# A change to a kernel

A Trainium2 kernel in raw Bass. Each change is traced through the code before it is run; then its result is given, and at the end why.

## The inputs

From the reference program:

~~~python
D_MODEL = 1024
BATCH = 1
SEQ = 256
DEPTH = 1
D_MIX = D_MODEL
D_A = D_MIX // 2
D_B = D_MIX - D_A
HEAD_CH = 64
N_HEADS_A = D_A // HEAD_CH
N_HEADS_B = D_B // HEAD_CH
CONV_A_WIDTH = 3
CONV_B_WIDTH = 31
D_IN = 3 * D_A + 2 * D_B
N_GROUPS = 4
EXPERTS_PER_GROUP = 8
N_EXPERTS = N_GROUPS * EXPERTS_PER_GROUP
TOP_K_IN_GROUP = 2
D_EXPERT = D_MODEL // 2
EPS = 1e-6
DEPTH_2 = 2
GRID_W = 64
Q_BLOCK = 128
ROPE_THETA = 10000.0
GQA_HEADS = 8
GQA_KV_HEADS = 2
GQA_GROUP = GQA_HEADS // GQA_KV_HEADS
GQA_HEAD_DIM = 64
GQA_WIDTH = GQA_HEADS * GQA_HEAD_DIM
GQA_KV_WIDTH = GQA_KV_HEADS * GQA_HEAD_DIM
MLA_HEADS = 8
MLA_Q_RANK = 256
MLA_KV_RANK = 128
MLA_NOPE_DIM = 64
MLA_ROPE_DIM = 32
MLA_V_DIM = 64
MLA_QK_DIM = MLA_NOPE_DIM + MLA_ROPE_DIM
MLA_WIDTH = MLA_HEADS * MLA_V_DIM
MIX_WIDTH = GQA_WIDTH + MLA_WIDTH
IN_SIZES = (GQA_WIDTH, GQA_KV_WIDTH, GQA_KV_WIDTH, MLA_Q_RANK, MLA_KV_RANK + MLA_ROPE_DIM)
IN_WIDTH = sum(IN_SIZES)
MEM_TOKENS = 256
MEM_HEADS = 4
def setup_inputs(seed=0):
    out = dict(first_inputs(seed))
    for name, value in second_inputs(seed + 1).items():
        if name != "x":
            out[name + "_2"] = value
    return out
def setup_inputs(seed=0):
    import zlib
    import numpy as np
    out = dict(_drawn_inputs(seed))
    spreads = {}
    factors = {'beta_a': 3.158,
     'norm_ffn_g': 2.953,
     'b_route_group': 8.0,
     'b_route_expert': 3.645,
     'gqa_q_norm_2': 6.07,
     'gqa_k_norm_2': 6.473,
     'mla_q_norm_2': 5.341,
     'mla_kv_norm_2': 3.224,
     'out_norm_gqa_2': 3.647,
     'out_norm_mla_2': 3.206,
     'ln_mem_2': 8.0,
     'ln_mem_kv_2': 8.0,
     'ln_ffn_2': 4.186,
     'ln_final_2': 2.788}
    for name, (base, spread) in spreads.items():
        noise = np.random.default_rng([zlib.crc32(name.encode()), seed]).standard_normal(out[name].shape)
        drawn = base * np.exp(spread * noise) if base else spread * noise
        out[name] = __import__('jax').numpy.asarray(drawn.astype(out[name].dtype))
    for name, factor in factors.items():
        out[name] = (out[name] * factor).astype(out[name].dtype)
    return out
~~~

## The kernel

This version passes the check below. Parts that the changes do not touch are left out, as marked.

~~~python
from contextlib import ExitStack, contextmanager
import numpy as np
import concourse.bass as bass
from concourse import mybir
F32 = mybir.dt.float32
U32 = mybir.dt.uint32
I32 = mybir.dt.int32
ALU = mybir.AluOpType
ACT = mybir.ActivationFunctionType
AX = mybir.AxisListType
P = 128
T = 256
TT = T // P
D = 1024
KD = D // P
EPS = 1e-6
BANK = 512
RING = 7
SLOT = 4096
DA = 512
CA = DA // P
TAPS_A, TAPS_B = 3, 31
PAD_A, PAD_B = TAPS_A // 2, TAPS_B // 2
GROUPS, PER_GROUP = 4, 8
E1 = GROUPS * PER_GROUP
C1 = 64
FF = 512
KF = FF // P
L2 = 2
HQ, HKV, HD = 8, 2, 64
HEADS_QK = HQ + HKV
Q_RANK, KV_RANK, NOPE, ROPE, VD = 256, 128, 64, 32, 64
QK = NOPE + ROPE
IN2 = HQ * HD + 2 * HKV * HD + Q_RANK + KV_RANK + ROPE
OFF_V = HEADS_QK * HD
OFF_QLAT = OFF_V + HKV * HD
OFF_KV = OFF_QLAT + Q_RANK
OFF_KR = OFF_KV + KV_RANK
MH, MD = 4, 128
E2 = 16
C2 = 2 * T // E2
GRID_W = 64
_COLS = {}
# ... lines 44 to 49 left out
N_CONST = _at
def shape_constants():
    c = np.zeros((P, N_CONST), np.float32)
    def put(name, value):
        a, b = _COLS[name]
        c[:, a:b] = value
# ... lines 56 to 71 left out
class Engine:
    def __init__(self, ops, sem):
        self.ops, self.sem, self.count, self.passed = ops, sem, 0, {}
    def after(self, *steps):
        for step in steps:
            if step is None:
                continue
            sem, value = step
            if self.passed.get(id(sem), 0) < value:
                self.ops.wait_ge(sem, value)
                self.passed[id(sem)] = value
    def step(self, instruction):
        instruction.then_inc(self.sem, 1)
        self.count += 1
        return (self.sem, self.count)
def build(nc, a, out):
    top = ExitStack()
    with top:
        program(nc, a, out, top)
def program(nc, a, out, top):
    def sem(name):
        return top.enter_context(nc.semaphore(name))
    def sb(name, shape, stack=top, dtype=F32):
        return stack.enter_context(nc.sbuf_tensor(name, shape, dtype))
    PE = Engine(nc.tensor, sem("pe_steps"))
    V = Engine(nc.vector, sem("vector_steps"))
    A = Engine(nc.scalar, sem("scalar_steps"))
    G = Engine(nc.gpsimd, sem("gpsimd_steps"))
    SP = Engine(nc.sync, sem("sync_steps"))
    vec, act, pool = nc.vector, nc.scalar, nc.gpsimd
    psum = top.enter_context(nc.psum_tensor("psum", [P, 8, BANK], F32))
    bank_read = [None] * 8
    bank_turn = [0]
    def next_bank():
        b = bank_turn[0] % 8
        bank_turn[0] += 1
        assert bank_read[b] != "pending", "a bank is taken whose reader isn't queued yet"
        PE.after(*(bank_read[b] or ()))
        bank_read[b] = "pending"
        return b
    def bank_free(b, *steps):
        bank_read[b] = steps
    def mm(o, lhsT, rhs, start=True, stop=True):
        return nc.tensor.matmul(o, lhsT, rhs, start=start, stop=stop)
    ring = sb("weight_ring", [P, RING, SLOT])
    ring_sems = [sem(f"slot_loaded_{i}") for i in range(RING)]
    stream = []
    def kp(w, k):
        return w.rearrange("(k p) n -> p k n", k=k)
    def pk(w, k):
        return w.rearrange("(p k) n -> p k n", k=k)
# ... lines 123 to 125 left out
    for half in range(2):
        stream.append((("w_out", half), kp(a["w_out"][0], KD)[:, :, half * 512:(half + 1) * 512]))
    def expert_stream(tag, up, gate, down, n):
        for e in range(n + 1):
            if e < n:
                stream.append(((tag, "gate", e), pk(gate[e], KD)))
                stream.append(((tag, "up", e), pk(up[e], KD)))
            if e > 0:
                stream.append(((tag, "down", e - 1), kp(down[e - 1], KF)))
    expert_stream("moe0", a["w3"][0], a["w1"][0], a["w2"][0], E1)
    for l in range(L2):
# ... lines 137 to 139 left out
        stream.append((("in", l, 2), w2in[:, :, 1024:IN2]))
        stream.append((("q_b", l), kp(a["w_q_b_2"][l], 2)))
        stream.append((("kv_b", l), kp(a["w_kv_b_2"][l], 1)))
        for half in range(2):
            stream.append((("w_o", l, half), kp(a["w_o_2"][l], KD)[:, :, half * 512:(half + 1) * 512]))
        stream.append((("mem_k", l), pk(a["w_mem_kv_2"][l], KD)[:, :, 0:512]))
        stream.append((("mem_v", l), pk(a["w_mem_kv_2"][l], KD)[:, :, 512:1024]))
        stream.append((("mem_q", l), pk(a["w_mem_q_2"][l], KD)))
        stream.append((("mem_o", l), kp(a["w_mem_o_2"][l], MH)))
        expert_stream(f"moe{l + 1}", a["w_up_2"][l], a["w_gate_2"][l], a["w_down_2"][l], E2)
    sent, taken = [0], [0]
    def send_next(released=None):
        n = sent[0]
        if n == len(stream):
            return
        sent[0] += 1
        src = stream[n][1]
        rows, cols = src.shape[1], src.shape[2]
        dst = ring[:, n % RING, 0:rows * cols].rearrange("p (k n) -> p k n", k=rows)
        SP.after(released)
        nc.sync.dma_start(dst, src).then_inc(ring_sems[n % RING], 16)
    def take(name):
        n = taken[0]
        taken[0] += 1
        assert stream[n][0] == name, (stream[n][0], name)
        rows, cols = stream[n][1].shape[1:]
        PE.after((ring_sems[n % RING], 16 * (n // RING + 1)))
        return ring[:, n % RING, 0:rows * cols].rearrange("p (k n) -> p k n", k=rows)
    def release(step):
        send_next(step)
    const = sb("shape_constants", [P, N_CONST])
    x = sb("residual", [P, TT, D])
    D_GAINS = ["norm_mix_g", "norm_ffn_g", "ln_mix_2", "ln_mem_2", "ln_mem_kv_2", "ln_ffn_2"]
    gain_rows = [(n, l) for n in D_GAINS for l in range(a[n].shape[0])]
    gains = sb("width_gains", [P, len(gain_rows), KD])
    ROWS = ["conv_b_bias", "ln_b_g", "ln_b_b", "beta_a", "beta_b", "conv_a_w",
            "out_norm_gqa_2", "out_norm_mla_2", "mla_q_norm_2", "mla_kv_norm_2"]
    row_at, n_rows = {}, 0
    for n in ROWS:
        row_at[n] = n_rows
        n_rows += int(np.prod(a[n].shape)) // P
    channel = sb("channel_vectors", [P, n_rows])
    taps_b = sb("taps_b", [P, TAPS_B * CA])
    route_w = sb("route_weights", [P, KD, GROUPS + E1])
    router2 = sb("router_weights", [P, L2, KD, E2])
    route_bias = sb("route_bias", [P, GROUPS + E1])
    qk_gain = sb("qk_gain", [P, L2, 2, HD])
    minus_half = sb("minus_half", [P, 16])
    eps_col = sb("eps_column", [P, 1])
    xr = sb("normed_rows", [P, TT, KD, P])
    hT = sb("normed_columns", [P, KD, T])
    def leave_bank(on_scalar, b, ready, copies):
        eng = A if on_scalar else V
        eng.after(ready)
        for dst, src, g in copies:
            if on_scalar:
                last = act.activation(dst, src, ACT.Copy, **({} if g is None else {"scale": g}))
            elif g is None:
                last = vec.tensor_copy(dst, src)
            else:
                last = vec.tensor_scalar(dst, src, g, None, ALU.mult)
        step = eng.step(last)
        bank_free(b, step)
        return step
    stats = sb("norm_stats", [P, 3, TT])
    junk = sb("squares", [P, TT, D])
    s_x, s_const, s_gain, s_rows, s_small = (sem(n) for n in (
        "x_loaded", "constants_loaded", "gains_loaded", "rows_loaded", "small_loaded"))
    act.dma_start(x[:, :, :], a["x"][0].rearrange("(t p) d -> p t d", p=P)).then_inc(s_x, 16)
    act.dma_start(const[:, :], a["constants"]).then_inc(s_const, 16)
    for i, (n, l) in enumerate(gain_rows):
        act.dma_start(gains[:, i, :], a[n][l].rearrange("(p k) -> p k", k=KD)).then_inc(s_gain, 16)
    gains_in = (s_gain, 16 * len(gain_rows))
    for _ in range(RING):
        send_next()
    first = ExitStack()
    rows_in = sb("rows_in", [n_rows, P], first)
    taps_in = sb("taps_in", [TAPS_B * CA, P], first)
# ... lines 218 to 223 left out
    small = 0
    def small_load(dst, src):
        nonlocal small
        pool.dma_start(dst, src).then_inc(s_small, 16)
        small += 16
    small_load(route_w[:, :, 0:GROUPS], pk(a["w_route_group"][0], KD))
# ... lines 230 to 237 left out
    def cst(name):
        lo, hi = _COLS[name]
        return const[:, lo:hi]
    ident, ones, headones, before, iota = (cst(n) for n in ("ident", "ones", "headones", "before", "iota"))
# ... lines 242 to 244 left out
    for eng in (PE, V):
# ... lines 246 to 255 left out
    for eng in (V, A):
        eng.after(channel_in, gains_in, eps_set)
    def ch(name, i, n=1):
        return channel[:, row_at[name] + i:row_at[name] + i + n]
    def power(dst, src, n, ready):
        G.after(ready)
        return G.step(pool.tensor_tensor(dst, src, minus_half[:, 0:n], ALU.pow))
    def rms_rows(src, ready, width=D):
        V.after(ready)
        s0 = V.step(vec.tensor_tensor_reduce(junk[:, 0, 0:width], src[:, 0, :], src[:, 0, :], 1.0, 0.0,
                                             ALU.mult, ALU.add, stats[:, 0, 0:1]))
        A.after(ready)
        s1 = A.step(act.activation(junk[:, 1, 0:width], src[:, 1, :], ACT.Square,
                                   accum_out=stats[:, 0, 1:2]))
        V.after(s0, s1)
        m = V.step(vec.tensor_scalar(stats[:, 1, :], stats[:, 0, :], 1.0 / width, EPS, ALU.mult, ALU.add))
        return power(stats[:, 2, :], stats[:, 1, :], TT, m)
    def norm_columns(src, ready, gain, rows, columns, rows_free=()):
        r = rms_rows(src, ready)
        V.after(r, *rows_free)
        A.after(r, *rows_free)
        by_tile = [src[:, t, :].rearrange("p (q k) -> p k q", k=KD) for t in range(TT)]
        scaled = (V.step(vec.tensor_scalar(rows[:, 0], by_tile[0], stats[:, 2, 0:1], None, ALU.mult)),
                  A.step(act.activation(rows[:, 1], by_tile[1], ACT.Copy, scale=stats[:, 2, 1:2])))
        PE.after(*scaled)
        done = []
        for k2 in range(0, KD, 2):
            b = next_bank()
            for k in (k2, k2 + 1):
                for t in range(TT):
                    o = (k - k2) * T + t * P
                    last = nc.tensor.transpose(psum[:, b, o:o + P], rows[:, t, k, :], ident)
            done.append(leave_bank((k2 // 2) % 2, b, PE.step(last),
                                   [(columns[:, k, :], psum[:, b, (k - k2) * T:(k - k2 + 1) * T],
                                     gains[:, gain, k:k + 1]) for k in (k2, k2 + 1)]))
        return done[-2:]
    def add_product(lhs, n_k, take_half, ready):
        PE.after(*ready)
        for half in range(2):
# ... lines 295 to 310 left out
    gate = sb("gate_or_c", [P, CA, T], first)
# ... lines 312 to 321 left out
    def project_part(part):
        w = take(("w_in", part))
        got = []
        for c2 in range(0, CA, 2):
            b = next_bank()
            for c in (c2, c2 + 1):
                for k in range(KD):
                    last = mm(psum[:, b, (c - c2) * T:(c - c2 + 1) * T], w[:, k, c * P:(c + 1) * P],
                              hT[:, k, :], k == 0, k == KD - 1)
            got.append((b, PE.step(last)))
        release(got[-1][1])
        return got
    def two(t, c2):
        return t[:, c2:c2 + 2, :]
    def bank2(b):
        return psum[:, b, :].rearrange("p (c t) -> p c t", c=2)
# ... lines 338 to 351 left out
    part_b = project_part(1)
    def taps(dst, src, n, weight, bias):
        acc = [None] * CA
        for j in range(n):
# ... lines 356 to 370 left out
    for i in range(2):
# ... lines 372 to 377 left out
        bank_free(part_in[i][0], va)
    def column_sum(lhsT, src, n, ready, bank=None):
        PE.after(*ready)
        b = next_bank()
        for c in range(n):
            last = mm(psum[:, b, 0:T], lhsT, src[:, c, :], c == 0, c == n - 1)
        return b, PE.step(last)
# ... lines 385 to 398 left out
    squared = A.step(act.activation(sq[:, CA:, :], yb, ACT.Square))
    b, summed = column_sum(ones, sq[:, CA:, :], CA, [squared])
    A.after(summed)
    root = A.step(act.activation(rstd[:, :], psum[:, b, 0:T], ACT.Sqrt, scale=1.0 / DA, bias=eps_col[:, :]))
    bank_free(b, root)
    V.after(root)
    inv = V.step(vec.reciprocal(rstd[:, :], rstd[:, :]))
    V.after(inv)
    normed = V.step(vec.tensor_tensor(yb, yb, rstd[:, :].unsqueeze(1).to_broadcast([P, CA, T]), ALU.mult))
    A.after(normed)
    for c in range(CA):
        s_yb = A.step(act.activation(y[:, CA + c, :], y[:, CA + c, :], ACT.Silu,
                                     scale=ch("ln_b_g", c), bias=ch("ln_b_b", c)))
    A.after(s_yb, ya)
    squared = A.step(act.activation(sq[:, :, :], y[:, :, :], ACT.Square))
    PE.after(squared)
    for c2 in range(0, 2 * CA, 2):
        b = next_bank()
        for c in (c2, c2 + 1):
            last = mm(psum[:, b, (c - c2) * T:(c - c2 + 1) * T], headones, sq[:, c, :])
        p = PE.step(last)
        A.after(p)
        root = A.step(act.activation(two(head_r, c2), bank2(b), ACT.Sqrt, scale=1.0 / 64, bias=eps_col[:, :]))
        bank_free(b, root)
        V.after(root)
        inv = V.step(vec.reciprocal(two(head_r, c2), two(head_r, c2)))
        V.after(inv)
        for c in (c2, c2 + 1):
            beta = ch("beta_a", c) if c < CA else ch("beta_b", c - CA)
            scaled = V.step(vec.scalar_tensor_tensor(out=y[:, c, :], in0=y[:, c, :], scalar=beta,
                                                     in1=head_r[:, c, :], op0=ALU.mult, op1=ALU.mult))
    x_ready = add_product(lambda k, t: y[:, k, t * P:(t + 1) * P], 2 * CA, lambda h: take(("w_out", h)),
                          [scaled])
    first.close()
    def slot_positions(stack, tag, E, chosen, ready):
        pos = sb(f"{tag}_positions", [P, TT, E], stack)
        off = sb(f"{tag}_not_chosen", [P, TT, E], stack)
        PE.after(ready)
        b = next_bank()
        mm(psum[:, b, 0:E], before, chosen[:, 0, :], True, True)
        mm(psum[:, b, E:2 * E], ones, chosen[:, 0, :], True, False)
        p = PE.step(mm(psum[:, b, E:2 * E], before, chosen[:, 1, :], False, True))
        V.after(ready)
        o = V.step(vec.tensor_scalar(off[:, :, :], chosen[:, :, :], -4096.0, 4096.0, ALU.mult, ALU.add))
        V.after(p, o)
        done = V.step(vec.tensor_tensor(pos[:, :, :], psum[:, b, 0:2 * E].rearrange("p (t e) -> p t e", t=TT),
                                        off[:, :, :], ALU.add))
        bank_free(b, done)
        V.after(done)
        return pos
    def experts(stack, tag, E, C, gain, pos, weight, ready):
        per = P // C
        n_groups = E // per
        pick = sb(f"{tag}_pick", [P, 2, TT, P], stack)
        share = sb(f"{tag}_share", [P, 2, TT, P], stack)
        shareT = sb(f"{tag}_shareT", [P, 2, T], stack)
        slotsT = sb(f"{tag}_slots_in", [P, 2, KD, P], stack)
        hidden = sb(f"{tag}_hidden", [P, 2, KF, C], stack)
        act_in = sb(f"{tag}_gate", [P, 2, KF, C], stack)
        yT = sb(f"{tag}_outT", [P, 2, KD, P], stack)
        y = sb(f"{tag}_out", [P, 2, D], stack)
        st = {}
        def gather(g):
            i = g % 2
            V.after(ready)
            V.after(st.get(("shareT_turn", g - 2)))
            V.after(st.get(("gathered_pe", g - 2)))
            for j in range(per):
                e = g * per + j
                for t in range(TT):
                    vec.tensor_scalar(pick[:, i, t, j * C:(j + 1) * C], iota[:, 0:C], pos[:, t, e:e + 1],
                                      None, ALU.is_equal)
                    last = vec.tensor_scalar(share[:, i, t, j * C:(j + 1) * C], iota[:, 0:C],
                                             pos[:, t, e:e + 1], weight[:, t, e:e + 1], ALU.is_equal, ALU.mult)
            built = V.step(last)
            PE.after(built)
            b = next_bank()
            for t in range(TT):
                last = nc.tensor.transpose(psum[:, b, t * P:(t + 1) * P], share[:, i, t, :], ident)
            p = PE.step(last)
            st["shareT_turn", g] = p
            A.after(p, st.get(("scattered_pe", g - 2)))
            c = A.step(act.activation(shareT[:, i, :], psum[:, b, 0:T], ACT.Copy))
            st["shareT", g] = c
            bank_free(b, c)
            V.after(st.get(("up_pe", g * per - per - 1)))
            for k4 in range(0, KD, 4):
                b = next_bank()
                for k in range(k4, k4 + 4):
                    o = (k - k4) * P
                    for t in range(TT):
                        last = mm(psum[:, b, o:o + P], xr[:, t, k, :], pick[:, i, t, :], t == 0, t == TT - 1)
                p = PE.step(last)
                V.after(p)
                e = V.step(vec.tensor_tensor(
                    slotsT[:, i, k4:k4 + 4, :], psum[:, b, :].rearrange("p (k s) -> p k s", k=4),
                    gains[:, gain, k4:k4 + 4].unsqueeze(2).to_broadcast([P, 4, P]), ALU.mult))
                bank_free(b, e)
            st["gathered_pe", g] = p
            st["slots", g] = e
        def up(e):
            g, j = divmod(e, per)
            i = g % 2
            PE.after(st["slots", g])
            b = next_bank()
            for m, name in enumerate(("gate", "up")):
                w = take((tag, name, e))
                for f in range(KF):
                    o = (m * KF + f) * C
                    for k in range(KD):
                        last = mm(psum[:, b, o:o + C], w[:, k, f * P:(f + 1) * P],
                                  slotsT[:, i, k, j * C:(j + 1) * C], k == 0, k == KD - 1)
                p = PE.step(last)
                release(p)
                if m == 0:
                    gate_done = p
            st["up_pe", e] = p
            A.after(p, st.get(("hidden", e - 2)))
            view = psum[:, b, 0:2 * KF * C].rearrange("p (m f c) -> p m f c", m=2, f=KF)
            s = A.step(act.activation(act_in[:, e % 2], view[:, 0], ACT.Silu))
            V.after(p, s, st.get(("down_pe", e - 2)))
            h = V.step(vec.tensor_tensor(hidden[:, e % 2], act_in[:, e % 2], view[:, 1], ALU.mult))
            st["hidden", e] = h
            bank_free(b, s, h)
        def down(e):
            g, j = divmod(e, per)
            i = g % 2
            PE.after(st["hidden", e])
            w = take((tag, "down", e))
            b = next_bank()
            for k in range(KD):
                for f in range(KF):
                    last = mm(psum[:, b, k * C:(k + 1) * C], w[:, f, k * P:(k + 1) * P],
                              hidden[:, e % 2, f, :], f == 0, f == KF - 1)
            p = PE.step(last)
            release(p)
            st["down_pe", e] = p
            A.after(p, st.get(("turned_pe", g - 2)))
            c = A.step(act.activation(yT[:, i, :, j * C:(j + 1) * C],
                                      psum[:, b, 0:KD * C].rearrange("p (k c) -> p k c", k=KD), ACT.Copy))
            bank_free(b, c)
            st["yT", g] = c
        def scatter(g):
            i = g % 2
            PE.after(st["yT", g])
            for k4 in range(0, KD, 4):
                b = next_bank()
                for k in range(k4, k4 + 4):
                    last = nc.tensor.transpose(psum[:, b, (k - k4) * P:(k - k4 + 1) * P], yT[:, i, k, :], ident)
                p = PE.step(last)
                A.after(p, st.get(("scattered_pe", g - 2)))
                c = A.step(act.activation(y[:, i, k4 * P:(k4 + 4) * P], psum[:, b, :], ACT.Copy))
                bank_free(b, c)
            st["turned_pe", g] = p
            PE.after(c, st["shareT", g])
            for t in range(TT):
                for half in range(2):
                    b = next_bank()
                    p = PE.step(mm(psum[:, b, :], shareT[:, i, t * P:(t + 1) * P],
                                   y[:, i, half * 512:(half + 1) * 512]))
                    V.after(p, st.get("added"))
                    cols = slice(half * 512, (half + 1) * 512)
                    added = V.step(vec.tensor_tensor(x[:, t, cols], x[:, t, cols], psum[:, b, :], ALU.add))
                    bank_free(b, added)
            st["scattered_pe", g] = p
            st["added"] = added
        gather(0)
        up(0)
        for e in range(1, E + 1):
            if e < E:
                if e % per == 0 or per == 1:
                    gather(e // per)
                up(e)
            down(e - 1)
            if (e - 1) % per == per - 1:
                scatter((e - 1) // per)
        return st["added"]
    def route_one(stack, ready):
        nl = GROUPS + E1
        lg = sb("route_logits", [P, TT, nl], stack)
        gmax = sb("route_gmax", [P, TT, 4], stack)
        ge = sb("route_group_exp", [P, TT, 8], stack)
        gidx = sb("route_group_index", [P, TT, 8], stack, U32)
        top = sb("route_top", [P, TT, 2, 8], stack)
        idx = sb("route_top_index", [P, TT, 2, 8], stack, U32)
        idxf = sb("route_index_f", [P, TT, 2, 8], stack)
        gsel = sb("route_group_mask", [P, TT, 8], stack)
        les = sb("route_group_logits", [P, TT, 8], stack)
        pe = sb("route_exp", [P, TT, 2], stack)
        one_hot = sb("route_one_hot", [P, TT, 2, 8], stack)
        c8 = sb("route_weights8", [P, TT, 2, 8], stack)
        wts = sb("route_combine", [P, TT, E1], stack)
        chosen = sb("route_chosen", [P, TT, E1], stack)
        PE.after(*ready, small_loaded)
        b = next_bank()
        for t in range(TT):
            for k in range(KD):
                last = mm(psum[:, b, t * nl:(t + 1) * nl], hT[:, k, t * P:(t + 1) * P], route_w[:, k, :],
                          k == 0, k == KD - 1)
        p = PE.step(last)
        def v(ins):
            V.after(V.step(ins))
        V.after(p, small_loaded)
        v(vec.memset(ge[:, :, :], -1.0))
        for t in range(TT):
            s = V.step(vec.tensor_tensor(lg[:, t, :], psum[:, b, t * nl:(t + 1) * nl], route_bias[:, :], ALU.add))
        bank_free(b, s)
        V.after(s)
        v(vec.tensor_reduce(gmax[:, :, 0:1], lg[:, :, 0:GROUPS], AX.X, ALU.max))
        g = V.step(vec.tensor_tensor(les[:, :, 0:GROUPS], lg[:, :, 0:GROUPS],
                                     gmax[:, :, 0:1].to_broadcast([P, TT, GROUPS]), ALU.subtract))
        A.after(g)
        s = A.step(act.activation(ge[:, :, 0:GROUPS], les[:, :, 0:GROUPS], ACT.Exp))
        V.after(s)
        v(vec.tensor_reduce(gmax[:, :, 1:2], ge[:, :, 0:GROUPS], AX.X, ALU.add))
        v(vec.reciprocal(gmax[:, :, 2:3], gmax[:, :, 1:2]))
        for t in range(TT):
            v(vec.max(top[:, t, 0, :], ge[:, t, :]))
            v(vec.max_index(gidx[:, t, :], top[:, t, 0, :], ge[:, t, :]))
            v(vec.tensor_copy(idxf[:, t, 0, :], gidx[:, t, :]))
            v(vec.tensor_scalar(gsel[:, t, :], iota[:, 0:8], idxf[:, t, 0, 0:1], None, ALU.is_equal))
            v(vec.tensor_tensor(gmax[:, t, 3:4], top[:, t, 0, 0:1], gmax[:, t, 2:3], ALU.mult))
            for j in range(GROUPS):
                le = lg[:, t, GROUPS + 8 * j:GROUPS + 8 * j + 8]
                if j == 0:
                    v(vec.tensor_scalar(les[:, t, :], le, gsel[:, t, 0:1], None, ALU.mult))
                else:
                    v(vec.scalar_tensor_tensor(out=les[:, t, :], in0=le, scalar=gsel[:, t, j:j + 1],
                                               in1=les[:, t, :], op0=ALU.mult, op1=ALU.add))
            v(vec.max(top[:, t, 1, :], les[:, t, :]))
            v(vec.max_index(idx[:, t, 1, :], top[:, t, 1, :], les[:, t, :]))
            v(vec.tensor_copy(idxf[:, t, 1, :], idx[:, t, 1, :]))
            last = V.step(vec.tensor_tensor(pe[:, t, :], top[:, t, 1, 0:2],
                                            top[:, t, 1, 0:1].to_broadcast([P, 2]), ALU.subtract))
        A.after(last)
        s = A.step(act.activation(pe[:, :, :], pe[:, :, :], ACT.Exp))
        V.after(s)
        v(vec.tensor_reduce(gmax[:, :, 0:1], pe[:, :, :], AX.X, ALU.add))
        v(vec.reciprocal(gmax[:, :, 1:2], gmax[:, :, 0:1]))
        v(vec.tensor_tensor(gmax[:, :, 2:3], gmax[:, :, 1:2], gmax[:, :, 3:4], ALU.mult))
        for t in range(TT):
            v(vec.tensor_scalar(pe[:, t, :], pe[:, t, :], gmax[:, t, 2:3], None, ALU.mult))
            for j in range(2):
                v(vec.tensor_scalar(one_hot[:, t, j, :], iota[:, 0:8], idxf[:, t, 1, j:j + 1], None, ALU.is_equal))
                v(vec.tensor_scalar(c8[:, t, j, :], one_hot[:, t, j, :], pe[:, t, j:j + 1], None, ALU.mult))
            v(vec.tensor_tensor(c8[:, t, 0, :], c8[:, t, 0, :], c8[:, t, 1, :], ALU.add))
            v(vec.tensor_tensor(one_hot[:, t, 0, :], one_hot[:, t, 0, :], one_hot[:, t, 1, :], ALU.add))
            for j in range(GROUPS):
                vec.tensor_scalar(wts[:, t, 8 * j:8 * j + 8], c8[:, t, 0, :], gsel[:, t, j:j + 1], None, ALU.mult)
                done = V.step(vec.tensor_scalar(chosen[:, t, 8 * j:8 * j + 8], one_hot[:, t, 0, :],
                                                gsel[:, t, j:j + 1], None, ALU.mult))
        return wts, chosen, done
    s1 = ExitStack()
    gain = gain_rows.index(("norm_ffn_g", 0))
    h_in = norm_columns(x, x_ready, gain, xr, hT)
    wts, chosen, routed = route_one(s1, h_in)
    pos = slot_positions(s1, "moe0", E1, chosen, routed)
    x_ready = experts(s1, "moe0", E1, C1, gain, pos, wts, routed)
    s1.close()
    s_row = sem("row_gain_loaded")
    row_gain_count = [0]
    def norm_rows(stack, name, src_gain, ready):
        row_gain = sb(f"{name}_row_gain", [P, D], stack)
        G.after(ready)
        pool.dma_start(row_gain[:, :], src_gain.partition_broadcast(P)).then_inc(s_row, 16)
        row_gain_count[0] += 16
        r = rms_rows(x, ready)
        V.after(r, (s_row, row_gain_count[0]))
        for t in range(TT):
            done = V.step(vec.scalar_tensor_tensor(out=x[:, t, :], in0=x[:, t, :], scalar=stats[:, 2, t:t + 1],
                                                   in1=row_gain[:, :], op0=ALU.mult, op1=ALU.mult))
        return done
    with ExitStack() as s:
        x_ready = norm_rows(s, "final1", a["norm_final_g"], x_ready)
    def softmax_heads(stack, tag, n, kdim, q_of, k_of, scale, before_turn, finish):
        w = sb(f"{tag}_weights", [P, 2, TT, T], stack)
# ... lines 675 to 678 left out
        st = {}
        def scores(h):
            i = h % 2
            b = next_bank()
            for t in range(TT):
                last = mm(psum[:, b, t * T:(t + 1) * T], q_of(h)[:, t * P:(t + 1) * P], k_of(h))
            p = PE.step(last)
            V.after(p, st.get(("exp", h - 2)))
            bank = psum[:, b, :].rearrange("p (t k) -> p t k", t=TT)
            m = V.step(vec.tensor_reduce(neg[:, i, :], bank, AX.X, ALU.max))
            V.after(m)
            m = V.step(vec.tensor_scalar(neg[:, i, :], neg[:, i, :], -scale, None, ALU.mult))
            A.after(p, m, st.get(("turned", h - 2)))
            for t in range(TT):
                s = A.step(act.activation(w[:, i, t, :], bank[:, t, :], ACT.Exp, scale=scale,
                                          bias=neg[:, i, t:t + 1], accum_out=tot[:, h, t:t + 1]))
            st["exp", h] = s
# ... lines 696 to 699 left out
            if before_turn:
                V.after(r)
                for t in range(TT):
                    st["ready", h] = V.step(vec.tensor_scalar(w[:, i, t, :], w[:, i, t, :], rec[:, h, t:t + 1],
                                                              None, ALU.mult))
        def turn(h):
            i = h % 2
            PE.after(st["ready", h])
# ... lines 708 to 730 left out
    def turn_block(src_of, n, rows, dst_of, ready, gain_of=None):
        PE.after(*ready)
        done = []
# ... lines 734 to 744 left out
    def parallel_mixer(stack, l, ready):
# ... lines 746 to 813 left out
        for half in range(2):
# ... lines 815 to 823 left out
        kv_done = e
        def rope(dst1, dst2, x1, x2, cos, sin, n, half, tmp):
            c = cos.unsqueeze(1).to_broadcast([P, n, half])
            s = sin.unsqueeze(1).to_broadcast([P, n, half])
            vec.tensor_tensor(tmp[:, 0:n, 0:half], x2, s, ALU.mult)
            vec.tensor_tensor(tmp[:, 0:n, half:2 * half], x1, s, ALU.mult)
            vec.tensor_tensor(dst1, x1, c, ALU.mult)
            m = V.step(vec.tensor_tensor(dst2, x2, c, ALU.mult))
            V.after(m)
            vec.tensor_tensor(dst1, dst1, tmp[:, 0:n, 0:half], ALU.subtract)
            r = V.step(vec.tensor_tensor(dst2, dst2, tmp[:, 0:n, half:2 * half], ALU.add))
            V.after(r)
            return r
# ... lines 837 to 855 left out
        def qk_src(i, t):
            if i < 4:
                return pair[:, t, i, :]
            return proj[:, t, HQ * HD:OFF_V]
# ... lines 860 to 888 left out
        def gqa_q(h):
            half = 64 * (h // 4)
            return qT[half:half + 64, h % 4, :]
        def gqa_k(h):
            half = 64 * (h // 4)
            return qT[half:half + 64, 4, :]
# ... lines 895 to 925 left out
    def memory_attention(stack, l, ready):
# ... lines 927 to 934 left out
        m_in = norm_columns(mem, (s_mem, 16 * (l + 1)), gain_rows.index(("ln_mem_kv_2", l)), xr, memT)
        def heads_T(name, src, dst):
            w = take(name)
            done = []
# ... lines 939 to 966 left out
        def finish(h, wT, rec):
            b = next_bank()
            for j in range(TT):
                last = mm(psum[:, b, 0:T], v[:, j, h * MD:(h + 1) * MD], wT[:, j, :], j == 0, j == TT - 1)
            p = PE.step(last)
            A.after(p)
            c = A.step(act.activation(oT[:, h, :], psum[:, b, 0:T], ACT.Copy))
            bank_free(b, c)
            return p, c
# ... lines 976 to 992 left out
    def route_two(stack, l, ready):
        aff = sb(f"r{l}_affinity", [P, TT, E2], stack)
        st_ = sb(f"r{l}_stats", [P, 2, TT], stack)
        affT = sb(f"r{l}_affinityT", [E2, T], stack)
        top = sb(f"r{l}_top", [E2, 8], stack)
        takenT = sb(f"r{l}_takenT", [E2, T], stack)
        chosen = sb(f"r{l}_chosen", [P, TT, E2], stack)
        PE.after(*ready)
        b = next_bank()
        for t in range(TT):
            for k in range(KD):
                last = mm(psum[:, b, t * E2:(t + 1) * E2], hT[:, k, t * P:(t + 1) * P], router2[:, l, k, :],
                          k == 0, k == KD - 1)
        p = PE.step(last)
        V.after(p)
        lg = psum[:, b, 0:TT * E2].rearrange("p (t e) -> p t e", t=TT)
        m = V.step(vec.tensor_reduce(st_[:, 0, :], lg, AX.X, ALU.max))
        V.after(m)
        d = V.step(vec.tensor_tensor(aff[:, :, :], lg, st_[:, 0, :].unsqueeze(2).to_broadcast([P, TT, E2]), ALU.subtract))
        bank_free(b, d)
        A.after(d)
        e = A.step(act.activation(aff[:, :, :], aff[:, :, :], ACT.Exp))
        V.after(e)
        m = V.step(vec.tensor_reduce(st_[:, 0, :], aff[:, :, :], AX.X, ALU.add))
        V.after(m)
        m = V.step(vec.reciprocal(st_[:, 1, :], st_[:, 0, :]))
        V.after(m)
        d = V.step(vec.tensor_tensor(aff[:, :, :], aff[:, :, :], st_[:, 1, :].unsqueeze(2).to_broadcast([P, TT, E2]), ALU.mult))
        PE.after(d)
        b = next_bank()
        for t in range(TT):
            last = nc.tensor.transpose(psum[0:E2, b, t * P:(t + 1) * P], aff[:, t, :], ident)
        p = PE.step(last)
        V.after(p)
        c = V.step(vec.tensor_copy(affT[:, :], psum[0:E2, b, 0:T]))
        bank_free(b, c)
        V.after(c)
        for _ in range(C2 // 8):
            m = V.step(vec.max(top[:, :], affT[:, :]))
            V.after(m)
            m = V.step(vec.match_replace(affT[:, :], top[:, :], affT[:, :], -1.0))
            V.after(m)
        m = V.step(vec.tensor_scalar(takenT[:, :], affT[:, :], 0.0, None, ALU.is_lt))
        PE.after(m)
        b = next_bank()
        for t in range(TT):
            last = nc.tensor.transpose(psum[:, b, t * E2:(t + 1) * E2], takenT[:, t * P:(t + 1) * P],
                                       ident[0:E2, 0:E2])
        p = PE.step(last)
        V.after(p)
        c = V.step(vec.tensor_copy(chosen[:, :, :], psum[:, b, 0:TT * E2].rearrange("p (t e) -> p t e", t=TT)))
        bank_free(b, c)
        return aff, chosen, c
    for l in range(L2):
        with ExitStack() as s:
            x_ready = parallel_mixer(s, l, x_ready)
        with ExitStack() as s:
            x_ready = memory_attention(s, l, x_ready)
        with ExitStack() as s:
            gain = gain_rows.index(("ln_ffn_2", l))
            h_in = norm_columns(x, x_ready, gain, xr, hT)
            aff, chosen, routed = route_two(s, l, h_in)
            pos = slot_positions(s, f"moe{l + 1}", E2, chosen, routed)
            x_ready = experts(s, f"moe{l + 1}", E2, C2, gain, pos, aff, routed)
    with ExitStack() as s:
        x_ready = norm_rows(s, "final2", a["ln_final_2"], x_ready)
    s_out = sem("output_written")
    SP.after(x_ready)
    nc.sync.dma_start(out[0].rearrange("(t p) d -> p t d", p=P), x[:, :, :]).then_inc(s_out, 16)
    nc.sync.wait_ge(s_out, 16)
    assert taken[0] == sent[0] == len(stream)
MLA_COLS = HQ * QK
_INS = ["x", "norm_mix_g", "w_in", "conv_a_w", "conv_b_w", "conv_b_bias", "ln_b_g", "ln_b_b", "beta_a",
        "beta_b", "w_out", "norm_ffn_g", "w_route_group", "b_route_group", "w_route_expert",
        "b_route_expert", "w1", "w3", "w2", "norm_final_g", "mem_2", "ln_mix_2", "w_in_2",
        "gqa_q_norm_2", "gqa_k_norm_2", "mla_q_norm_2", "mla_kv_norm_2", "w_q_b_2", "w_kv_b_2",
        "out_norm_gqa_2", "out_norm_mla_2", "w_o_2", "ln_mem_2", "ln_mem_kv_2", "w_mem_q_2",
        "w_mem_kv_2", "w_mem_o_2", "ln_ffn_2", "w_router_2", "w_gate_2", "w_up_2", "w_down_2",
        "ln_final_2"]
def kernel(**inputs):
    import concourse.bacc as bacc
    from concourse.bass_utils import run_bass_kernel_spmd
    nc = bacc.Bacc("TRN2", target_bir_lowering=False, num_devices=1)
    arrays = {n: np.ascontiguousarray(inputs[n]) for n in _INS}
    arrays["constants"] = shape_constants()
    args = {n: nc.dram_tensor(n, v.shape, mybir.dt.from_np(v.dtype), kind="ExternalInput").ap()
            for n, v in arrays.items()}
    out = nc.dram_tensor("out", (1, T, D), F32, kind="ExternalOutput").ap()
    build(nc, args, out)
    r = run_bass_kernel_spmd(nc, [arrays], core_ids=[0])
    return r.results[0]["out"]
~~~

## The check

Each version is built for the chip and then run in the instruction-level simulator with its race detector on. The run must end, and the outputs must be finite and agree with the reference within bounds. A version can fail by a data race, a semaphore race, a deadlock, NaN or inf, wrong values, a read of memory that it has not written, or a refusal by the build. The simulator fills memory that was never written with NaN and refuses most reads of bytes that still belong to an earlier tile.

## Change 1, to the kernel above

~~~diff
--- before.py
+++ after.py
@@ -445,7 +445,19 @@
                                         off[:, :, :], ALU.add))
         bank_free(b, done)
         V.after(done)
-        return pos
+        if E == E2:
+            return pos, None
+        most = sb(f"{tag}_most", [P, 2], stack)
+        most_int = sb(f"{tag}_most_int", [P, 1], stack, I32)
+        PE.after(done)
+        b = next_bank()
+        mm(psum[:, b, 0:E], ones, chosen[:, 0, :], True, False)
+        p = PE.step(mm(psum[:, b, 0:E], ones, chosen[:, 1, :], False, True))
+        V.after(p)
+        m = V.step(vec.tensor_reduce(most[:, 0:1], psum[:, b, 0:E], AX.X, ALU.max))
+        bank_free(b, m)
+        V.after(m)
+        return pos, (most_int, V.step(vec.tensor_copy(most_int[:, :], most[:, 0:1])))
     def experts(stack, tag, E, C, gain, pos, weight, ready):
         per = P // C
         n_groups = E // per
@@ -455,7 +467,6 @@
         slotsT = sb(f"{tag}_slots_in", [P, 2, KD, P], stack)
         hidden = sb(f"{tag}_hidden", [P, 2, KF, C], stack)
         act_in = sb(f"{tag}_gate", [P, 2, KF, C], stack)
-        yT = sb(f"{tag}_outT", [P, 2, KD, P], stack)
         y = sb(f"{tag}_out", [P, 2, D], stack)
         st = {}
         def gather(g):
@@ -500,57 +511,47 @@
             g, j = divmod(e, per)
             i = g % 2
             PE.after(st["slots", g])
-            b = next_bank()
-            for m, name in enumerate(("gate", "up")):
+            views, ends = [], []
+            for name in ("gate", "up"):
                 w = take((tag, name, e))
+                b = next_bank()
                 for f in range(KF):
-                    o = (m * KF + f) * C
                     for k in range(KD):
-                        last = mm(psum[:, b, o:o + C], w[:, k, f * P:(f + 1) * P],
-                                  slotsT[:, i, k, j * C:(j + 1) * C], k == 0, k == KD - 1)
+                        last = mm(psum[:, b, f * P:(f + 1) * P], w[:, k, f * P:(f + 1) * P],
+                                  slotsT[:, i, k, :], k == 0, k == KD - 1)
                 p = PE.step(last)
                 release(p)
-                if m == 0:
-                    gate_done = p
+                views.append(psum[:, b, :].rearrange("p (f s) -> p f s", f=KF)[:, :, j * C:(j + 1) * C])
+                ends.append((b, p))
             st["up_pe", e] = p
-            A.after(p, st.get(("hidden", e - 2)))
-            view = psum[:, b, 0:2 * KF * C].rearrange("p (m f c) -> p m f c", m=2, f=KF)
-            s = A.step(act.activation(act_in[:, e % 2], view[:, 0], ACT.Silu))
+            A.after(ends[0][1], st.get(("hidden", e - 2)))
+            s = A.step(act.activation(act_in[:, e % 2], views[0], ACT.Silu))
+            bank_free(ends[0][0], s)
             V.after(p, s, st.get(("down_pe", e - 2)))
-            h = V.step(vec.tensor_tensor(hidden[:, e % 2], act_in[:, e % 2], view[:, 1], ALU.mult))
+            h = V.step(vec.tensor_tensor(hidden[:, e % 2], act_in[:, e % 2], views[1], ALU.mult))
             st["hidden", e] = h
-            bank_free(b, s, h)
+            bank_free(ends[1][0], h)
         def down(e):
             g, j = divmod(e, per)
             i = g % 2
             PE.after(st["hidden", e])
             w = take((tag, "down", e))
-            b = next_bank()
-            for k in range(KD):
+            slots = slice(j * C, (j + 1) * C)
+            for half in range(2):
+                b = next_bank()
                 for f in range(KF):
-                    last = mm(psum[:, b, k * C:(k + 1) * C], w[:, f, k * P:(k + 1) * P],
-                              hidden[:, e % 2, f, :], f == 0, f == KF - 1)
-            p = PE.step(last)
+                    last = mm(psum[slots, b, :], hidden[:, e % 2, f, :], w[:, f, half * 512:(half + 1) * 512],
+                              f == 0, f == KF - 1)
+                p = PE.step(last)
+                A.after(p, st.get(("scattered_pe", g - 2)))
+                c = A.step(act.activation(y[slots, i, half * 512:(half + 1) * 512], psum[slots, b, :], ACT.Copy))
+                bank_free(b, c)
             release(p)
             st["down_pe", e] = p
-            A.after(p, st.get(("turned_pe", g - 2)))
-            c = A.step(act.activation(yT[:, i, :, j * C:(j + 1) * C],
-                                      psum[:, b, 0:KD * C].rearrange("p (k c) -> p k c", k=KD), ACT.Copy))
-            bank_free(b, c)
-            st["yT", g] = c
+            st["y", g] = c
         def scatter(g):
             i = g % 2
-            PE.after(st["yT", g])
-            for k4 in range(0, KD, 4):
-                b = next_bank()
-                for k in range(k4, k4 + 4):
-                    last = nc.tensor.transpose(psum[:, b, (k - k4) * P:(k - k4 + 1) * P], yT[:, i, k, :], ident)
-                p = PE.step(last)
-                A.after(p, st.get(("scattered_pe", g - 2)))
-                c = A.step(act.activation(y[:, i, k4 * P:(k4 + 4) * P], psum[:, b, :], ACT.Copy))
-                bank_free(b, c)
-            st["turned_pe", g] = p
-            PE.after(c, st["shareT", g])
+            PE.after(st["y", g], st["shareT", g])
             for t in range(TT):
                 for half in range(2):
                     b = next_bank()
@@ -573,6 +574,105 @@
             if (e - 1) % per == per - 1:
                 scatter((e - 1) // per)
         return st["added"]
+    def overflow(tag, E, C, gain, pos, weight, most, ready, gate_w, up_w, down_w):
+        most_int, counted = most
+        for eng in (PE, V, A, G, SP):
+            eng.after(counted)
+        largest = nc.values_load(most_int[0:1, 0:1], min_val=0, max_val=T)
+        own = [top.enter_context(nc.semaphore(f"overflow_{n}")) for n in ("pe", "vector", "scalar", "load")]
+        loaded = own[3]
+        def end_of_turn():
+            nc.all_engine_barrier()
+            for x_ in own:
+                nc.sync.sem_clear(x_)
+            nc.all_engine_barrier()
+        with nc.If(largest > C):
+            with ExitStack() as s:
+                now = sb(f"{tag}_over_position", [P, 2, TT, 1], s)
+                here = sb(f"{tag}_over_positions", [P, TT, E], s)
+                pick = sb(f"{tag}_over_pick", [P, TT, C], s)
+                share = sb(f"{tag}_over_share", [P, TT, C], s)
+                shareT = sb(f"{tag}_over_shareT", [C, T], s)
+                slotsT = sb(f"{tag}_over_slots_in", [P, KD, C], s)
+                hidden = sb(f"{tag}_over_hidden", [P, 2, KF, C], s)
+                y = sb(f"{tag}_over_out", [C, D], s)
+                w = sb(f"{tag}_over_w", [P, SLOT], s)
+                for ops in (nc.tensor, nc.vector, nc.scalar, nc.gpsimd, nc.sync):
+                    for sem_, value in ready:
+                        ops.wait_ge(sem_, value)
+                copied = own[1]
+                vec.tensor_copy(here[:, :, :], pos[:, :, :]).then_inc(copied, 1)
+                end_of_turn()
+                with nc.Fori(1, T // C):
+                    vec.tensor_scalar(here[:, :, :], here[:, :, :], -float(C), None, ALU.add).then_inc(own[1], 1)
+                    end_of_turn()
+                    with nc.Fori(0, E) as e:
+                        pe, v, a_ = (Engine(o, x_) for o, x_ in zip((nc.tensor, nc.vector, nc.scalar), own))
+                        sp = nc.sync
+                        def load(src, k, after, turn):
+                            if after is not None:
+                                sp.wait_ge(*after)
+                            sp.dma_start(w[:, :].rearrange("p (k n) -> p k n", k=k),
+                                         src[bass.ds(e, 1)].squeeze(0)).then_inc(loaded, 16)
+                            pe.after((loaded, 16 * turn))
+                            return w[:, :].rearrange("p (k n) -> p k n", k=k)
+                        gate = load(gate_w.rearrange("e (p k) n -> e p k n", k=KD), KD, None, 1)
+                        vec.tensor_copy(now[:, 0], here[:, :, bass.ds(e, 1)])
+                        v.after(v.step(vec.tensor_copy(now[:, 1], weight[:, :, bass.ds(e, 1)])))
+                        for t in range(TT):
+                            vec.tensor_scalar(pick[:, t, :], iota[:, 0:C], now[:, 0, t], None, ALU.is_equal)
+                            built = v.step(vec.tensor_scalar(share[:, t, :], iota[:, 0:C], now[:, 0, t],
+                                                             now[:, 1, t], ALU.is_equal, ALU.mult))
+                        pe.after(built)
+                        for t in range(TT):
+                            nc.tensor.transpose(psum[0:C, 0, t * P:(t + 1) * P], share[:, t, :], ident)
+                        for k in range(KD):
+                            for t in range(TT):
+                                p = mm(psum[:, 1, k * C:(k + 1) * C], xr[:, t, k, :], pick[:, t, :],
+                                       t == 0, t == TT - 1)
+                        p = pe.step(p)
+                        v.after(p)
+                        vec.tensor_copy(shareT[:, :], psum[0:C, 0, 0:T])
+                        slots = v.step(vec.tensor_tensor(
+                            slotsT[:, :, :], psum[:, 1, 0:KD * C].rearrange("p (k s) -> p k s", k=KD),
+                            gains[:, gain, :].unsqueeze(2).to_broadcast([P, KD, C]), ALU.mult))
+                        pe.after(slots)
+                        for m in range(2):
+                            if m == 1:
+                                gate = load(up_w.rearrange("e (p k) n -> e p k n", k=KD), KD, p, 2)
+                            for f in range(KF):
+                                for k in range(KD):
+                                    p = mm(psum[:, 2 + m, f * C:(f + 1) * C], gate[:, k, f * P:(f + 1) * P],
+                                           slotsT[:, k, :], k == 0, k == KD - 1)
+                            p = pe.step(p)
+                        down = load(down_w.rearrange("e (k p) n -> e p k n", k=KF), KF, p, 3)
+                        a_.after(p)
+                        sil = a_.step(act.activation(hidden[:, 0], psum[:, 2, 0:KF * C].rearrange(
+                            "p (f c) -> p f c", f=KF), ACT.Silu))
+                        v.after(p, sil)
+                        h = v.step(vec.tensor_tensor(hidden[:, 1], hidden[:, 0], psum[:, 3, 0:KF * C].rearrange(
+                            "p (f c) -> p f c", f=KF), ALU.mult))
+                        pe.after(h)
+                        for half in range(2):
+                            for f in range(KF):
+                                p = mm(psum[0:C, 4 + half, :], hidden[:, 1, f, :],
+                                       down[:, f, half * 512:(half + 1) * 512], f == 0, f == KF - 1)
+                        p = pe.step(p)
+                        v.after(p)
+                        for half in range(2):
+                            c = v.step(vec.tensor_copy(y[:, half * 512:(half + 1) * 512], psum[0:C, 4 + half, :]))
+                        pe.after(c)
+                        for t in range(TT):
+                            for half in range(2):
+                                p = pe.step(mm(psum[:, 6 + half, :], shareT[:, t * P:(t + 1) * P],
+                                               y[:, half * 512:(half + 1) * 512]))
+                                cols = slice(half * 512, (half + 1) * 512)
+                                v.after(p)
+                                added = v.step(vec.tensor_tensor(x[:, t, cols], x[:, t, cols],
+                                                                 psum[:, 6 + half, :], ALU.add))
+                            pe.after(added)
+                        end_of_turn()
+        nc.end_ifs()
     def route_one(stack, ready):
         nl = GROUPS + E1
         lg = sb("route_logits", [P, TT, nl], stack)
@@ -652,8 +752,10 @@
     gain = gain_rows.index(("norm_ffn_g", 0))
     h_in = norm_columns(x, x_ready, gain, xr, hT)
     wts, chosen, routed = route_one(s1, h_in)
-    pos = slot_positions(s1, "moe0", E1, chosen, routed)
-    x_ready = experts(s1, "moe0", E1, C1, gain, pos, wts, routed)
+    pos, most = slot_positions(s1, "moe0", E1, chosen, routed)
+    with ExitStack() as s:
+        x_ready = experts(s, "moe0", E1, C1, gain, pos, wts, routed)
+    overflow("moe0", E1, C1, gain, pos, wts, most, [x_ready], a["w1"][0], a["w3"][0], a["w2"][0])
     s1.close()
     s_row = sem("row_gain_loaded")
     row_gain_count = [0]
@@ -1052,7 +1154,7 @@
             gain = gain_rows.index(("ln_ffn_2", l))
             h_in = norm_columns(x, x_ready, gain, xr, hT)
             aff, chosen, routed = route_two(s, l, h_in)
-            pos = slot_positions(s, f"moe{l + 1}", E2, chosen, routed)
+            pos, _ = slot_positions(s, f"moe{l + 1}", E2, chosen, routed)
             x_ready = experts(s, f"moe{l + 1}", E2, C2, gain, pos, aff, routed)
     with ExitStack() as s:
         x_ready = norm_rows(s, "final2", a["ln_final_2"], x_ready)
~~~

### Trace

1. The diff, hunk by hunk.
 - `slot_positions`: for E = 32 it adds `most` [P,2], `most_int` [P,1] in `s1`, one more bank, two matmuls, a max and a cast. It now returns a pair.
 - `experts`: `yT` is removed.
 - `up`: two banks in place of one. Each matmul streams all 128 slots, and `views` picks C of them.
 - `down`: the output is `psum[slots, b, :]`, two banks per expert, copied by ScalarE straight into `y[slots, i, ...]`.
 - `scatter`: the transposes are gone; it waits on `st["y", g]`.
 - `overflow`: a register load on all engines, four semaphores, `nc.If`, and two nested loops with their own buffers and fixed banks 0 to 7.
 - Callers: `experts` gets an inner stack, then `overflow`, then `s1.close()`. The E2 call unpacks a pair.

2. The count. `mm(psum[:, b, 0:E], ones, chosen[:, 0, :], True, False)` and its partner sum 256 tokens for each of 32 experts onto every partition. `PE.after(ready)` ran earlier for `chosen`. VectorE waits for `p`, reduces to `most[:, 0:1]`, waits `m`, and casts to I32. The bank is freed by `m`, its only reader. The unused `most[:, 1:2]` is never read. This closes.

3. `up`, arithmetic. `psum[:, b, f * P:(f + 1) * P]` for f = 0..3 fills columns 0..511, exactly one bank. The starts for f = 1, 2, 3 clear the bank's written bits, but earlier f groups are finished and their data stays. The rhs `slotsT[:, i, k, :]` now includes the other experts' columns. Are those written? `gather(g)` writes `slotsT[:, i, k4:k4 + 4, :]` over all 128 slots, from `pick` with per * C = 128 (2*64 and 4*32). Yes.

4. `up`, reuse. `gather(g)` overwrites `slotsT[g % 2]` after `up_pe` of expert g*per - per - 1. For g = 2, per = 2 that is expert 3-2 = 1, the last of group 0. In a middle trip, g = 9 waits for expert 15, the last of group 7. The last trip g = 15 waits for expert 27, the last of group 13. The wider read is covered because that step follows all of those matmuls.

5. `up`, banks. Both are "pending" until `bank_free(ends[0][0], s)` and `bank_free(ends[1][0], h)`. Could `next_bank` assert? At most two are pending, and they are neighbours, so the assert is not met. ScalarE starts the gate bank after its own `p`, while PE writes the next bank: different banks. `act_in[e % 2]` waits for `("hidden", e - 2)`, and `hidden[e % 2]` waits for `("down_pe", e - 2)`. Closed.

6. `down`. The lhsT `hidden[:, e % 2, f, :]` is [128, C] and the rhs is [128, 512], so the output is [C, 512] at partition j*C: 0 or 64 for C = 64, and 0, 32, 64, 96 for C = 32. The Trainium skill's TensorE page on small matmuls allows column tiles starting at those partitions. ScalarE reads and writes the same partitions. The four f matmuls accumulate with start on the first only. Each half has its own bank, `p` and `c`. `release(p)` follows the second half, so the weight slot is refilled only after both.

7. `y` reuse. `down` of group g waits for `("scattered_pe", g - 2)`. For g = 2, `scatter(0)` is emitted at e = 2 after `down(1)`, before `down(4)`, so the key exists. `scatter` waits for `st["y", g]`, the last copy. ScalarE is strict FIFO and its semaphore counts in order, so earlier copies are covered. All 128 partitions of `y` are written by j = 0..per-1. The removed waits on `turned_pe` guarded only `yT`.

8. Weight names. The stream has `expert_stream("moe0", a["w3"][0], a["w1"][0], ...)`, with up first. `overflow` receives w1 as gate and w3 as up. They agree, and take order is unchanged.

9. Is the branch taken? The previous code drops tokens past 64 slots and passes the check, so counts above 64 are not indicated. The body must still build. Its shapes: gate view 8*512 = 4096 and down view 4*1024 = 4096 fit `w`; transposes give [64,128] in `psum[0:C, 0, ...]`; bank 1 holds 8*64 = 512 columns; banks 2 and 3 hold 256; `now[:, 0, t]` is [P,1]. The buffers total about 27 KB, less than the 34.8 KB that `experts` took before. No illegal operand shows. The behaviour of the register load and the loops in the builder is not printed.

10. If the branch were taken, do old users of the reused `experts` bytes finish? Every engine waits for `ready`, the last VectorE add, which follows the last PE matmul and the ScalarE copies behind it. Yes. `end_of_turn` clears the four private semaphores between barriers. The `passed` caches of the outer engines are not altered in the branch.

11. The register read. `for eng in (PE, V, A, G, SP): eng.after(counted)` orders the read of `most_int` after its writer on each engine. What orders its readers against the next writer of those bytes? `s1.close()` frees `most_int` directly after `overflow`. Then `norm_rows` allocates `final1_row_gain` [P, 1024], 4096 bytes per partition.

12. The overlap in bytes, taking reuse from the base of `s1`: logits 288, gmax 32, ge 64, gidx 64, top 128, idx 128, idxf 128, gsel 64, les 64, exp 16, one_hot 128, weights8 128, combine 256, chosen 256, positions 256, not_chosen 256, most 8. That puts `most_int` near byte 2264, inside 0..4095. Modest alignment padding does not move it past 4096.

13. The ordering in the not-taken case. The writer is `pool.dma_start(row_gain[:, :], ...)`, after `G.after(ready)` with `ready` = the last `added` of `experts`. That step comes before the loads in VectorE's stream. PE's load sits behind its last matmul, and `added` proves the matmul done, not the load after it. ScalarE and SP loads likewise carry no semaphore that Pool waits for. Only Pool's own load precedes its DMA by its own stream. The Trainium skill's overview says engines run in parallel and synchronize only through semaphores. The printed barriers are only inside `end_of_turn`, in the skipped body. So PE, ScalarE, VectorE and SP reads of `most_int` are unordered with the DMA write, unless `nc.If` or `end_ifs` brings a barrier, which is not printed.

14. Later code. `x_ready` stays a valid VectorE count. The `E == E2` call discards None. No hang is seen: SP reaches its load after its ring sends, and `counted` was met long before.

15. Ranking. The `experts` rewrite closes everywhere, with `y[slots, ...]` guarded by `scattered_pe`. The one open access is the cross-engine read of `most_int` against the reuse of its bytes by `final1_row_gain`. In practice the DMA is slow and the load early, but nothing printed orders them, and a race detector that tracks register loads should report it. The forecast is a data race, with real doubt over implicit barriers in the branch.

Verdict before the run: it fails with a data race (chance of passing: 45 in 100).

### Result

The version failed with a data race.

~~~text
RaceCondition: Single-core race (core 0)
WRITE(final1_row_gain) without proper synchronization with prior op READ(moe0_most_int) which is SP_sequencer instruction #115, but this WRITE is only synchronized with SP_sequencer instructions through #107. The current op is SDMA packets on SWDGE queue 0 (qPoolDynamic) engines 0,1,2,3,4,5,6,7,8,9,10,11,12,13,14,15 (#21 on engine 0).
Prior Instruction I-4674 :  SP TensorLoad wait:S[vector_steps]>=236 out=[R[SP_tmp_load_moe0_most_int_4669]] in=[dt.int32@moe0_most_int_set:[[1, 1], [1, 1]]] 
Current Instruction I-4983 :  PL DMACopy wait:S[vector_steps]>=380 out=[dt.float32@final1_row_gain_set:[[1024, 128], [1, 1024]]] in=[dt.float32@norm_final_g_set:[[0, 128], [1, 1024]]] queue=qPoolDynamic mode=Copy oob_is_err=True cce_op=AluOpType.bypass single_packet=False ant_dge_precooked=False  update:S[row_gain_loaded]+=16
~~~

## Trying a fix

Step 13 found this fault: SP's `TensorLoad` of `moe0_most_int`, #115, against Pool's `final1_row_gain` DMA, synchronized only through #107. The other engines' loads share the slip. Bytes allocated in `top` before `first` are never reused, so every load is covered.

~~~diff
--- before.py
+++ after.py
@@ -187,4 +187,5 @@
     minus_half = sb("minus_half", [P, 16])
     eps_col = sb("eps_column", [P, 1])
+    most_int = sb("moe0_most_int", [P, 1], dtype=I32)
     xr = sb("normed_rows", [P, TT, KD, P])
     hT = sb("normed_columns", [P, KD, T])
@@ -449,5 +450,4 @@
             return pos, None
         most = sb(f"{tag}_most", [P, 2], stack)
-        most_int = sb(f"{tag}_most_int", [P, 1], stack, I32)
         PE.after(done)
         b = next_bank()
~~~

`most_int` keeps one writer, the cast, which all five loads await through `counted`; no later tile takes its bytes. The cost is one 4-byte column for the whole program, before padding. The message's gap between #107 and #115 suggests that the branch with its barriers was skipped. What remains is the unrun later part: the two E2 layers use column tiles at partitions 0, 32, 64 and 96, and may reveal another fault. Chance of passing: 82 in 100.

The patched version passed the check.

The pass confirms that bytes kept for the whole program cure the race, with no added wait and nothing of the change given up but a little SBUF; the patched version was not run on a chip. "The other engines' loads share the slip" is too wide: Pool's own load precedes its DMA in its stream. The size of the gap between #107 and #115 says nothing of the branch. The missing order does: the barriers of `end_of_turn`, had they run, would have ordered SP's load before the DMA. So the failed run points to a skipped branch, and its body remains unproven.

## Why change 1 failed

The deciding rule is that a read on one engine must be ordered before another engine's overwrite of the same bytes. The Trainium skill's overview says that engines synchronize only through semaphores, and a count reached before a load says nothing of that load. Before the change no register load read `s1`, and the last `added` covered the readers of its bytes.

A chip has the same unordered pair. A late load would take gain bits as the count and could make SP's branch differ from the others. SP's lag is probably short against the DMA's latency, so harm is possible but not certain (not run).

The trace in hindsight. The forecast was right. Step 13 decided it, with the byte overlap of step 12, whose sum of 2264 recounts correctly before padding.

The message settles the doubt over implicit barriers: nothing orders SP's load before the DMA in the simulated run. It names SP only, so the PE, ScalarE and VectorE pairs of step 13 are likely but unreported. The patched version's pass also supports the closures for `up`, `down` and `y` in steps 3 to 7, as far as the simulator goes.

Step 9 inferred that the branch is not taken from the earlier pass, which the missing order in the message supports, and steps 9 and 13 left the builder's loads and `nc.If` open.

To carry over. When a change adds a register load of an SBUF value on one or more engines, check that each engine's load, not just the value's producer, is ordered before the next tensor written over those bytes once the stack closes.
